# A change to a kernel

A Trainium2 kernel in raw Bass. Each change is traced through the code before it is run; then its result is given, and at the end why.

## The inputs

From the reference program:

~~~python
D_MODEL = 1024
BATCH = 1
SEQ = 512
DEPTH = 1
MEM_LEN = 256
ROPE_THETA = 500000.0
EPS = 1e-6
NEG = -1e30
Q_BLOCK = 128
N_BRANCH = 3
BRANCH_WIDTH = 512
A_HEADS = 8
A_HEAD_DIM = 64
A_ROT = A_HEAD_DIM // 4
IDX_HEADS = 8
IDX_DIM = 64
IDX_ROT = IDX_DIM // 4
TOPK_MAX = 256
B_HEADS = 8
B_NOPE = 64
B_ROPE = 32
B_VDIM = 64
B_QK = B_NOPE + B_ROPE
B_Q_RANK = 384
B_KV_RANK = 256
M_HEADS = 4
M_HEAD_DIM = 128
SPLITS = (
    A_HEADS * A_HEAD_DIM,
    A_HEADS * A_HEAD_DIM,
    A_HEADS * A_HEAD_DIM,
    IDX_HEADS * IDX_DIM,
    IDX_DIM,
    IDX_HEADS,
    BRANCH_WIDTH,
    B_Q_RANK,
    B_KV_RANK,
    B_ROPE,
    BRANCH_WIDTH,
    M_HEADS * M_HEAD_DIM,
    BRANCH_WIDTH,
    N_BRANCH * D_MODEL,
)
D_IN = (4 * A_HEADS * A_HEAD_DIM + IDX_DIM + IDX_HEADS + BRANCH_WIDTH
        + B_Q_RANK + B_KV_RANK + B_ROPE + BRANCH_WIDTH
        + M_HEADS * M_HEAD_DIM + BRANCH_WIDTH + N_BRANCH * D_MODEL)
POOL_WINDOWS = (2, 4, 8, 16)
N_HEADS = 16
def setup_inputs(seed=0):
    out = dict(first_inputs(seed))
    for name, value in second_inputs(seed + 1).items():
        if name != "x":
            out[name + "_2"] = value
    return out
def setup_inputs(seed=0):
    import zlib
    import numpy as np
    out = dict(_drawn_inputs(seed))
    spreads = {}
    factors = {'g_norm': 8.0,
     'g_qn_a': 8.0,
     'g_kn_a': 8.0,
     'g_cq': 8.0,
     'g_ckv': 8.0,
     'g_qn_b': 8.0,
     'g_kn_b': 8.0,
     'g_mem': 8.0,
     'g_qn_m': 8.0,
     'g_kn_m': 8.0,
     'pe_k_2': 64.0,
     'pe_v_2': 30.28,
     'norm_mix_2': 8.0,
     'w_in_2': 5.917,
     'w_pool_2': 6.052,
     'pool_scale_2': 8.0,
     'w_ck1_2': 8.0,
     'w_ck2_2': 8.0,
     'w_cv1_2': 8.0,
     'w_cv2_2': 8.0,
     'w_proj_pool_2': 6.054,
     'w_proj_nsa_2': 8.0,
     'w_out_2': 5.795,
     'norm_mlp_2': 64.0,
     'w_ff1_2': 8.0,
     'w_ff2_2': 8.0}
    for name, (base, spread) in spreads.items():
        noise = np.random.default_rng([zlib.crc32(name.encode()), seed]).standard_normal(out[name].shape)
        drawn = base * np.exp(spread * noise) if base else spread * noise
        out[name] = __import__('jax').numpy.asarray(drawn.astype(out[name].dtype))
    for name, factor in factors.items():
        out[name] = (out[name] * factor).astype(out[name].dtype)
    return out
~~~

## The kernel

This version passes the check below. Parts that the changes do not touch are left out, as marked.

~~~python
from contextlib import ExitStack
import itertools
import numpy as np
import concourse.bass as bass
from concourse import mybir
ALU = mybir.AluOpType
ACT = mybir.ActivationFunctionType
AX = mybir.AxisListType
F32 = mybir.dt.float32
F32R = mybir.dt.float32r
I32 = mybir.dt.int32
P = 128
S = 512
TT = S // P
D = 1024
KT = D // P
NEG = -1e30
TAKEN = -3e38
BIG = 3e38
EPS = 1e-6
TOPK = 128
TWO_PI = 2 * np.pi
ROUND = 1.5 * 2.0 ** 23
PI_LOW = 3.1415925
QA, KA, VA, QI, KI, WI, ZA, CQ, CKV, KR, ZB, QM, ZM, GATES = (
    0, 512, 1024, 1536, 2048, 2112, 2120, 2632, 3016, 3272, 3304, 3816, 4328, 4840)
KVB, QB, KB, YTA, YTB, YTM = 0, 1024, 1792, 2760, ZB, ZM
GATED, MERGED, XRES = 512, 1536, 3816
U2, Q2, KC2, VC2, KS2, VS2, KW2, VW2, GN2, GATES2 = (
    0, 512, 1536, 1664, 1792, 1920, 2048, 2176, 2304, 2352)
IN2_W = GATES2 // 6
W1C = 2352
POOLC, WPOOLC = 3376, 3664
GATED2 = 512
NCMP = 31
HEADS = 8
WINDOWS = (2, 4, 8, 16)
# ... lines 38 to 44 stand in the diff
CMP_MAX, CMP_SHIFT, CMP_EXP = (1, 1, 30, 42), (1, 1, 34, 43), (1, 1, 35, 43)
CMP_SUM, CMP_NORM, CMP_T = (2, 10, 38, 46), (3, 11, 39, 47), (11, 19, 43, 51)
SCORE_BANKS, TURN_BANK = ((0, 1), (2, 3)), 6
PAIR_GATE0, PAIR_UQ, PAIR_UKV, PAIR_GATE1, PAIR_MERGE, PAIR_OUT1, PAIR_IN2, PAIR_M2, PAIR_OUT2, PAIR_FF = (
    48, 52, 54, 58, 54, 90, 104, 128, 156, 170)
RING = 4
IN1_AT, MEM_AT = (0, 1, 2, 3, 4, 5, 8, 9, 10, 11), (6, 7)
CKV_END = CQ + 300
IN1_PIECES = ((slice(QI, KI),), (slice(KI, ZA), slice(CQ, CKV_END)), (slice(QA, KA),), (slice(KA, VA),), (slice(VA, QI),),
              (slice(ZA, CQ),), (slice(CKV_END, ZB),), (slice(ZB, QM),), (slice(QM, ZM),), (slice(ZM, GATES),))
IN1_FEATURES = (5, 7, 9)
IN1_TWICE = 1
STRIP_GATE0, STRIP_UQ, STRIP_UKV, STRIP_GATE1, STRIP_MERGE, STRIP_OUT1, STRIP_IN2, STRIP_M2, STRIP_OUT2, STRIP_FF = (
    12, 13, 14, 17, 16, 28, 30, 36, 44, 46)
STRIPS = ("A" * 12 + "D" + "AAAA" + "D" + "DD" + "DDDD" * 2 + "DD" + "A" * 6 + "D" * 8 + "DD"
          + "D" * 8 + "DD")
PAIRS_OF = [4] * 13 + [2, 1, 2, 1] + [4] + [2, 2] + [4, 4, 2, 2] * 2 + [10, 4] + [4] * 6 + [4, 4, 2, 2, 4, 4, 4, 4] + [10, 4] + [4] * 8 + [2, 2]
PAIR_LAST, STRIP_LAST = PAIR_FF + 32, STRIP_FF + 8
PRODUCTS = (6, 1, 7, 5, 4, 2, 3)
ITEMS = (1, 6, 7, 5, 4, 2, 3)
ITEMS_D, ITEMS_P = (6, 1, 7, 5, 4), (2, 3)
OUT_PRODUCTS = (1, 7, 4, 6, 2, 5, 3)
QUADRANT = {1: (0, 0), 2: (1, 0), 3: (1, 1), 5: (0, 0), 7: (0, 1), 4: (1, 0), 6: (1, 1)}
# ... lines 68 to 72 left out
CHUNK_BUFFER = (0, 1, 0, 1, 0, 0, 0, 0)
SUM_PAIRS = [p0 + 2 * OUT_PRODUCTS.index(m) + q for p0 in (PAIR_OUT1, PAIR_OUT2) for m in OF_SUMS for q in range(2)]
# ... lines 75 to 84 left out
def in1_width(strip):
    if strip in MEM_AT:
        return S
    return sum(c.stop - c.start for c in IN1_PIECES[IN1_AT.index(strip)])
# ... lines 89 to 130 left out
def constants():
# ... lines 132 to 139 left out
    pos = (np.arange(TT)[None, :] * P + p[:, None]).astype(np.float64)
# ... lines 141 to 152 left out
    for g, w in enumerate(WINDOWS):
# ... lines 154 to 165 left out
def two_block_kernel(
# ... lines 167 to 170 left out
    with ExitStack() as ctx:
# ... lines 172 to 212 left out
        rot_b = [place(f"rot_b{r}", [P, 4, 256], where=w) for r, w in enumerate((E, E + 7680))]
        prob_t = place("prob_t", [P, 2, S], where=E + 6144)
        sc = place("sc", [P, 4, S], where=E + 7168)
        ys = [[place(f"ys_{part}{b}", [P, 4, S], F32R, where=E + 4096 * b + 2048 * k)
               for k, part in enumerate(("hi", "lo"))] for b in range(2)]
# ... lines 218 to 229 left out
        for n, name in enumerate(("b11", "b12", "b21", "b22", "t1", "t2", "t4")):
            quarter[name] = place("quarter_" + name, [P, 2, S], where=free[n])
        item_hi, item_lo = {}, {}
        for n, (m, name) in enumerate(((1, "b11"), (2, "b21"), (3, "b22"), (4, "t4"), (5, "t1"), (6, "t2"), (7, "b12"))):
            item_lo[m] = place(f"item_lo{m}", [P, 2, S], F32R, where=free[("b11", "b12", "b21", "b22", "t1", "t2", "t4").index(name)])
# ... lines 235 to 239 left out
        a1_hi, a1_lo = (place(f"a1_{part}", [P, 4, 256], F32R, where=E + 4096 + 1024 * k) for k, part in enumerate(("hi", "lo")))
        a22_hi, a22_lo = (place(f"a22_{part}", [P, 2, 256], F32R, where=E + 6144 + 512 * k) for k, part in enumerate(("hi", "lo")))
# ... lines 242 to 256 left out
        sums_d = [[nc.dram_tensor(f"sums_{part}{n}", (D, D), F32, kind="Internal").ap() for part in ("hi", "lo")]
# ... lines 258 to 311 left out
        sums = place("sums", [P, 8])
        rsum = place("rsum", [P, 8])
        cmax = place("cmax", [P, TT, HEADS])
        csum = place("csum", [P, TT, HEADS])
        gsig = place("gsig", [P, TT, 48])
        sc_c = proj[:, :, KC2:KC2 + 256].rearrange("p t (h n) -> p t h n", h=HEADS)
        probs_c = proj[:, :, POOLC:POOLC + 256]
        beside = place("beside", [P, TT, 38 * P], F32R, where=0)
        pool_parts = (beside[:, :, 2464:2976], beside[:, :, 2976:3488])
        queries = [q_parts[:, h, :] for h in range(HEADS)]
        queries2 = [queries, [projr[:, h // 2, XRES + S * (h % 2):XRES + S * (h % 2) + S] for h in range(HEADS)]]
        keys2 = [[[k_parts[:, kind, part, :] for part in range(2)] for kind in range(2)],
                 [[projr[:, 2 * kind + part, U2:U2 + S] for part in range(2)] for kind in range(2)]]
        index_keys = [ix_k[:, part, :] for part in range(2)]
        ys_a = (beside[:, :, 32:544], beside[:, :, 544:1056])
        x1_d = nc.dram_tensor("x1_d", (S, D), F32, kind="Internal").ap()
        bank = [ctx.enter_context(nc.psum_tensor(f"bank{i}", [P, 512], F32)) for i in range(8)]
        VEC = dict(norm=0, mem=8, qb=16, kb=17, qa=18, ka=19, qm=20, km=21,
                   mix=22, mlp=30, pool=38, cq=42, ckv=45, pek=47, pev=63)
        names = (
            "x_in", "x_in1", "x_in2", "x_rest", "norm_in", "gains_in", "ident_in", "mem_in", "cst_in", "late_in", "vec_in", "pos_in", "row_in", "xres_in", "spilled", "w1_in", "wc2_in", "w1v_in",
            "pool_in", "wpool_in", "fin_in", "stored",
            "hi_made", "lo_made", "pair_used", "emptied_a", "emptied_d",
# ... lines 335 to 341 stand in the diff
            "quarter_in0", "quarter_in1", "quarter_in2", "quarter_in3", "t_made", "item_hi", "item_lo", "item_lo_p", "u_made", "r_squared", "product_done", "product_added", "sums_joined",
            "zeros_set", "keys_twice", "chunk_in0", "chunk_in1", "chunk_summed", "chunk_hi", "chunk_lo", "chunk_out0", "chunk_out1", "row_sums", "sums_hi", "sums_lo", "out_added",
            "first_hi", "first_lo", "y_gained", "x_out", "x_out_f", "x_out_a", "first_gained")
        sem = {n: ctx.enter_context(nc.semaphore(n)) for n in names}
        landed_lo = [ctx.enter_context(nc.semaphore(f"landed_lo{i}")) for i in range(RING)]
        landed = [ctx.enter_context(nc.semaphore(f"landed{i}")) for i in range(RING)]
        UNITS, PASSES = [], []
        STAGE_UNITS, STAGE_PASSES = {}, {}
        def add_pass(stage, units, **empty):
            STAGE_UNITS.setdefault(stage, [len(UNITS), 0])
            STAGE_PASSES.setdefault(stage, [len(PASSES), 0])
            for j, u in enumerate(units):
                UNITS.append(dict(dict(start=True, stop=True, gate=None, k_lo=None), **u,
                                  pas=len(PASSES), first=j == 0, last=j == len(units) - 1))
            PASSES.append(dict(last=len(UNITS) - 1, **empty))
            STAGE_UNITS[stage][1] = len(UNITS)
            STAGE_PASSES[stage][1] = len(PASSES)
        def score_banks(stage, pos):
            first = {0: (4, 5), 1: (6, 7), 2: (4, 5)}.get(pos) if stage == "b" else None
# ... lines 361 to 367 stand in the diff
        def allow_mask(i):
            o = 0 if i == 1 else 256 if i == 2 else 640
            return causal_mask(0) if i == 0 else allow[:, o:o + (i + 1) * P]
        def half_rows(h):
            return slice(64 * (h % 2), 64 * (h % 2) + 64)
        def unit(h, i, width=64, **rest):
            return dict(rows=half_rows(h) if width == 64 else slice(0, P), cols=slice(i * P, (i + 1) * P), **rest)
        for pair in range(HEADS // 2):
            add_pass("a", [unit(h, i, q=q_t[half_rows(h), pair, i * P:(i + 1) * P],
                                k=k_t[half_rows(h), pair, 0:(i + 1) * P], mask=allow_mask(i), n=(i + 1) * P,
                                v=[proj[:, t, VA + 64 * h:VA + 64 * h + 64] for t in range(i + 1)], scale=64 ** -0.5)
                           for i in LARGE_SMALL for h in (2 * pair, 2 * pair + 1)],
                     z=proj[:, pair, ZA:ZA + S], y=proj[:, pair, ZA:ZA + S])
        for pair in range(HEADS // 2):
            add_pass("b", [
                unit(h, i, q=q_t[0:96, h % 4, i * P:(i + 1) * P], k=k_t[0:96, h % 4, 0:(i + 1) * P],
                     mask=causal_mask(i), n=(i + 1) * P, scale=96 ** -0.5,
                     v=[proj[:, t, KVB + 128 * h + 64:KVB + 128 * h + 128] for t in range(i + 1)])
                for i in LARGE_SMALL for h in (2 * pair, 2 * pair + 1)],
                     z=proj[:, pair, ZB:ZB + S], y=proj[:, pair, ZB:ZB + S])
        for h in range(4):
            add_pass("b", [unit(h, i, width=P, q=q_t[:, h, i * P:(i + 1) * P], k=k_t[:, h, 0:256],
                                mask=causal[:, 0:256], n=256, scale=P ** -0.5,
                                v=[kvm[:, t, 512 + P * h:512 + P * h + P] for t in range(2)]) for i in range(TT)],
                     z=proj[:, h, ZM:ZM + S], y=proj[:, h, ZM:ZM + S])
        def nsa_unit(g, pair, i, kind, odd):
            h = 2 * pair + odd
            u = dict(q=queries2[g][h][:, i * P:(i + 1) * P], scale=64 ** -0.5, stop=kind == 2,
                     start=pair % 2 == 0 and i == LARGE_SMALL[0] and kind == 1,
                     gate=gsig[:, i, 24 * g + 3 * h + kind:24 * g + 3 * h + kind + 1])
            vc = (VS2, VW2)[kind - 1] + 64 * g
            k_hi, k_lo = (part[:, 0:(i + 1) * P] for part in keys2[g][kind - 1])
            u.update(k=k_hi, k_lo=k_lo, n=(i + 1) * P, mask=causal_mask(i),
                     v=[proj[:, t, vc:vc + 64] for t in range(i + 1)])
            return unit(h, i, **u)
        for g in range(2):
            for pair in range(HEADS // 2):
                add_pass("n", [nsa_unit(g, pair, i, kind, odd)
                               for kind in (1, 2) for i in LARGE_SMALL for odd in range(2)],
                         z=None, y=proj[:, pair, Q2 + S * g:Q2 + S * g + S])
# ... lines 408 to 418 left out
        def prob_slots(stage):
            if stage == "a":
                more = [proj[:, 3, QI:QI + P], proj[:, 3, KA:KA + P]]
                more += [proj[:, t, c:c + w] for t, (c, w) in enumerate(((2720, 384), (2744, 384), (2640, 256), (2664, 256)))]
# ... lines 423 to 425 left out
            else:
                more = [sc[:].rearrange("p a b -> p (a b)")[:, 1792:2048], prob_small[:]]
                more += [proj[:, t, c:c + w] for t, (c, w) in enumerate(((KB, 384), (KB, 384), (KB + 80, 256), (KB + 104, 256)))]
            return [prob_t[:, k, :] for k in range(2)] + more
        def copied_to(homes, u):
            n = UNITS[u]["n"]
# ... lines 432 to 435 left out
        def pairs_in(stage):
            u0, u1 = STAGE_UNITS[stage]
            return u0 // 2, u1 // 2
        ORDER = {stage: list(range(*pairs_in(stage))) for stage in STAGE_UNITS}
        p_n = pairs_in("n")[0]
        for step_, turns in TURN_BEFORE.items():
            where = ORDER["b"].index(pairs_in("b")[0] + step_)
            ORDER["b"][where:where] = turns
        def entry(stage, pos):
            order = ORDER[stage]
            return order[pos] if 0 <= pos < len(order) else None
        def is_step(e):
            return isinstance(e, int)
        def applied_at(stage, pos):
# ... lines 450 to 454 left out
            return [p for p in (entry(stage, q) for q in of) if is_step(p)]
        def place_of(p):
            return (p - p_n) % 4 if p >= p_n else None
        def heads_first(stage, pos):
            behind = [entry(stage, pos - LAG[stage] - n) for n in (2, 3)]
# ... lines 460 to 462 left out
        def turn_of(e):
            k = TURNS.index(e)
            return k, k - 4 if e[0] == "m" else int(e[1])
        def key_turns(e):
            return sum(t in KEY_TURNS for t in TURNS[:TURNS.index(e) + 1])
# ... lines 468 to 473 left out
        def wait_copied(eng, u):
            if u >= 0:
                eng.wait_ge(sem["copied_d" if copier(u) == "D" else "copied_a"], copies(copier(u), u))
# ... lines 477 to 480 left out
        def _(sp):
# ... lines 482 to 541 left out
            for s in range(2):
                for q, halves in enumerate((2, 1)):
# ... lines 544 to 566 left out
            def out_weights(n, p0, w):
                for c in (4 * n + 2, 4 * n + 3):
                    sp.wait_ge(sem[f"chunk_out{CHUNK_BUFFER[c]}"], 64 * chunk_uses(c))
                for i, m in enumerate(OUT_PRODUCTS):
# ... lines 571 to 581 left out
            for j in range(6):
                c = (j + 3) % 6 * IN2_W
                for q in range(4):
# ... lines 585 to 594 left out
                    elif j == 3 and q == 0:
                        for k, w in enumerate((w_ck2_2, w_cv2_2)):
# ... lines 597 to 611 left out
            sp.wait_ge(sem["scores"], len(UNITS))
# ... lines 613 to 615 left out
            sp.wait_ge(sem["probs_t"], len(UNITS))
# ... lines 617 to 622 left out
            def ff2_quarters(f):
                b11, b12, b21, b22 = (0, "b11", 0, 0), (1, "b12", 0, 1), (2, "b21", 1, 0), (3, "b22", 1, 1)
                for n, name, q, s in (b11, b12, b22, b21) if isinstance(f, int) else (b11, b12, b21, b22):
                    if not isinstance(f, int):
                        sp.wait_ge(sem["product_done"], f * 7 + (PRODUCTS.index(RAW_FREE[name]) - 6))
# ... lines 628 to 650 left out
        def _(pool):
# ... lines 652 to 681 left out
            def attention(stage):
                slots = sc_slots(stage)
                u0 = STAGE_UNITS[stage][0]
                for u in range(*STAGE_UNITS[stage]):
                    w = UNITS[u]
                    if stage == "n" and (u - u0) % 2 == 0 and (u - u0) // 2 in CMP_NORM:
                        n = CMP_NORM.index((u - u0) // 2)
# ... lines 689 to 693 left out
                    if stage == "b" and u - u0 in (20, 28):
                        p = PAIR_MERGE + (10 if u - u0 == 20 else 11)
                        split(p, p % RING, 2, S)
                    v = slots[u % SC][:, 0:w["n"]]
                    pool.wait_ge(sem["rsums"], u // 2 + 1)
                    gate = 1.0 if w["gate"] is None else w["gate"]
                    pool.tensor_scalar(v, v, rsum[:, u % SC:u % SC + 1], gate, ALU.mult, ALU.mult)\
                        .then_inc(sem["normed"], 1)
# ... lines 702 to 709 left out
            for k, (made, done) in enumerate((("first_hi", "first_lo"), ("hi_made", "lo_made"))):
# ... lines 711 to 750 left out
            def split_out(p0):
                for i, m in enumerate(OUT_PRODUCTS):
# ... lines 753 to 770 left out
            def items_lo(i, t):
                pool.wait_ge(sem["item_lo"], at(i, lambda j: 5 * t(j) + 5))
                for m in ITEMS_P:
                    pool.wait_ge(sem["item_hi"], at(i, lambda j: 7 * t(j) + ITEMS.index(m) + 1))
# ... lines 775 to 789 left out
        def _(pe):
# ... lines 791 to 801 left out
            def scores_taken(stage):
                wait(pe, sem["masked"], STAGE_UNITS[stage][1])
            def passes_emptied(stage):
                pe.wait_ge(sem["o_emptied"], STAGE_PASSES[stage][1])
# ... lines 806 to 828 left out
            def last_pair_in_halves(s, slot, kt0, x_parts, before):
                x_hi, x_lo = x_parts
                for n, part in enumerate(((2, 3), (0, 1))):
                    before(kt0 + n)
                    for kk in range(2):
                        wh, wl, kt = w_hi[:, slot, kk, :], w_lo[:, slot, kk, :], kt0 + kk
                        for b in part:
                            c = slice(b * P, b * P + P)
                            for j, (lhs, rhs) in enumerate(((wh[:, c], x_hi[:, kt, :]), (wh[:, c], x_lo[:, kt, :]),
# ... lines 838 to 846 left out
            def strip_products(s, p0, tiles, halves, kt0, x_parts, width, feature_major, first=True, last=True,
                               tok=TT, before=None):
                x_hi, x_lo = x_parts
                for q in range(tiles):
# ... lines 851 to 854 left out
                    for kk in range(n_half):
# ... lines 856 to 860 left out
                        for b in range(tok):
# ... lines 862 to 871 left out
                            for j, (lhs, rhs) in enumerate(terms):
# ... lines 873 to 894 left out
            def out_products(n, s, p0):
                a_hi, a_lo = xt
                for i, m in enumerate(OUT_PRODUCTS):
# ... lines 898 to 903 left out
                    if m in S_ORDER:
                        k = S_ORDER.index(m)
# ... lines 906 to 909 left out
                    for q in range(2):
                        p = p0 + 2 * i + q
                        slot = p % RING
                        for j, (rows, whole) in enumerate(((rows_hi, w_hi), (rows_lo, w_hi), (rows_hi, w_lo))):
# ... lines 914 to 917 left out
                            if j < 2 and m in S_ORDER:
                                pe.wait_ge(sem[("sums_hi", "sums_lo")[j]], 4 * n + S_ORDER.index(m) + 1)
# ... lines 920 to 928 left out
                        for k in range(4):
                            turn_x(n + 1, k)
            def raw_parts(r):
                def before(kt):
                    if r and kt in (2, 3):
                        turn_x(r, 2 * kt)
                        turn_x(r, 2 * kt + 1)
                    ready = 8 * r + (max(kt, 3) if r else kt) + 1
                    pe.wait_ge(sem["xt_hi"], ready)
                    pe.wait_ge(sem["xt_lo"], ready)
                    if r == 0 and kt in (2, 3):
                        pe.wait_ge(sem["xt_lo"], 2 * kt - 2)
                        turn_x(0, 2 * kt)
                        turn_x(0, 2 * kt + 1)
                    if r == 2 and kt == 7:
                        pe.wait_ge(sem["r_spread"], 2)
                        transposes([(r_cols[:, t, :], P, P) for t in range(TT)])(bank[4]).then_inc(sem["r_turned"], 1)
                return before
            def scores(u, b, c=0):
                w = UNITS[u]
                o = bank[b][:, c:c + w["k"].shape[-1]]
                ins = pe.matmul(o, w["q"], w["k"], start=True, stop=w["k_lo"] is None)
# ... lines 951 to 971 stand in the diff
                strip(0, lambda _: IN1_AT[j], lambda _: 4 * IN1_AT[j], 4, xt, in1_width(IN1_AT[j]), j in IN1_FEATURES,
                      before=before)
            def mem_strip(b):
                strip(0, lambda _: MEM_AT[b], lambda _: 4 * MEM_AT[b], 4, (mt_hi, mt_lo), S, False, tok=2)
            def strip_left(n):
                pe.wait_ge(sem["emptied_a"], strips_emptied("A", n))
            def strip_scaled(n):
                pe.wait_ge(sem["emptied_d"], strips_emptied("D", n))
            def memory_rows(kt):
                if kt == 4:
                    strip_left(0)
                    pe.wait_ge(sem["vec_in"], 16 * 7)
                    pe.wait_ge(sem["gains_in"], 16 * 8)
                    group("vec2", 0, transposes([(vec_b[:, :], 63, P)]))
                    pe.wait_ge(sem["mem_in"], 16)
                if kt >= 4:
                    k = kt - 4
                    group("mem", k, transposes([(proj[:, t, 2792 + P * (2 * k + j):2792 + P * (2 * k + j) + P], P, P)
                                                for j in range(2) for t in range(2)]))
            def index_columns(kt):
                if kt == 4:
                    strip_left(1)
# ... lines 994 to 1001 left out
            def index_scores(part):
                def before(kt):
                    if kt == 2:
                        strip_left(2 + part)
                    if kt >= 2:
                        for n in (12 * part + 2 * kt - 4, 12 * part + 2 * kt - 3):
# ... lines 1008 to 1010 left out
                            o, q = bank[4 * (1 - part) + n % 4][:, 0:(i + 1) * P], q_parts[:, h, i * P:(i + 1) * P]
# ... lines 1012 to 1042 left out
            def first_pair():
# ... lines 1044 to 1049 left out
                for k, made in enumerate(("first_hi", "hi_made")):
# ... lines 1051 to 1055 left out
                for k, done in enumerate(("first_lo", "lo_made")):
# ... lines 1057 to 1059 left out
            def idle_products(count, n):
                for _ in range(count):
# ... lines 1062 to 1093 left out
            def turn(u, src):
                n_all, c = UNITS[u]["n"], P if place_of(u // 2) == 2 else 0
# ... lines 1096 to 1098 left out
                ins.then_inc(sem["probs_t"], 1)
            def apply_tile(u, t, src):
                w = UNITS[u]
# ... lines 1102 to 1105 left out
                if t == nt - 1:
                    ins.then_inc(sem["applied"], 1)
# ... lines 1108 to 1113 left out
            def compressed_rows(g, banks, quads=(0, 1)):
                for quad in quads:
                    pe.wait_ge(sem["cmp_evicted"], 2 * g + quad + 1)
                    transposes([(cmp_rows[:, quad, i * P:i * P + P], P, P) for i in range(TT)])(bank[banks[quad]])\
                        .then_inc(sem["cmp_turned"], 1)
            def turn_compressed(g, quad, first_pass):
# ... lines 1120 to 1122 left out
                pe.wait_ge(sem["o_emptied"], first_pass + quad)
# ... lines 1124 to 1127 left out
            def apply_compressed(g, quad, pas):
                pe.wait_ge(sem["cmp_copied_d" if quad else "cmp_copied_a"], g + 1)
                pe.wait_ge(sem["o_emptied"], pas)
                for half_ in range(2):
                    r = half_rows(half_)
                    pe.matmul(bank[4 + (pas + half_) % 2][:], v_c[r, 2 * g + half_, :], probs_c[r, :, P * quad:P * quad + P],
                              start=half_ == 1, stop=False, skip_group_check=True)
            def turn_step(stage, pos):
                p, sc_of = entry(stage, pos), sc_slots(stage)
                if is_step(p):
# ... lines 1138 to 1140 left out
                    for u in (2 * p, 2 * p + 1):
                        pe.wait_ge(sem["normed"], u + 1)
# ... lines 1143 to 1154 left out
            def heads_kept(e):
                pe.wait_ge(sem["heads_a"], TURNS.index(e) + 1)
# ... lines 1157 to 1169 left out
            def position(stage, pos):
# ... lines 1171 to 1174 left out
                e, two_back = entry(stage, pos), entry(stage, pos - 2)
                entering = pos == lag
                if entering:
                    if not nsa:
                        wait(pe, sem["masked"], 2 * two_back + 2)
                    if stage != "b":
                        pe.wait_ge(sem["gate_half"], half_no)
                if turns_first(stage, pos) or entering:
                    turn_step(stage, pos - lag)
                if entering and stage == "b":
                    pe.wait_ge(sem["gate_half"], half_no)
                if pos == lag + 1 and stage == "b":
                    strip_scaled(entry_strip_)
                if e is not None and pos >= AHEAD:
                    if two_back in TURNS:
                        heads_kept(two_back)
                    elif two_back is not None and not nsa:
                        wait(pe, sem["masked"], 2 * two_back + 2)
                    if e in TURNS:
                        turn_heads(e, score_banks(stage, pos))
                    else:
                        if stage == "b" and e - p0 in (8, 12, 16, 20):
                            heads_kept(TURNS[(e - p0 - 8) // 2 + 1])
# ... lines 1198 to 1204 stand in the diff
                        turn_compressed(n // 2, n % 2, UNITS[2 * p0]["pas"] + 4 * (n // 2))
                if not (turns_first(stage, pos) or entering):
                    turn_step(stage, pos - lag)
                if pos == (7 if nsa else 5) and stage != "b":
                    pe.wait_ge(sem["gate_half"], half_no + 1)
                for p in applied_at(stage, pos):
                    one, two = 2 * p, 2 * p + 1
                    wait_copied(pe, one)
                    wait_copied(pe, two)
                    w = UNITS[one]
                    if w["first"] and w["pas"] >= 2:
                        pe.wait_ge(sem["o_emptied"], w["pas"] - 1)
                    if w["first"] and w["pas"] == STAGE_PASSES[stage][0] + 1 and stage != "b":
                        strip_scaled(entry_strip_)
                    p_one, p_two = prob_of[one % len(prob_of)], prob_of[two % len(prob_of)]
                    if nsa and UNITS[two]["last"] and (p - p0) // 8 % 2 == 0:
                        apply_compressed((p - p0) // PER_GROUP, (p - p0) // 16 % 2, w["pas"])
                    if w["rows"] != UNITS[two]["rows"]:
                        for t in range(len(w["v"])):
                            apply_tile(one, t, p_one)
                            apply_tile(two, t, p_two)
                    else:
                        for t in range(len(w["v"])):
                            apply_tile(one, t, p_one)
                        for t in range(len(UNITS[two]["v"])):
# ... lines 1230 to 1320 left out
            def in2(j, before):
                strip(0, lambda _: STRIP_IN2 + j, lambda _: PAIR_IN2 + 4 * j, 4, xt, IN2_W, False, before=before)
# ... lines 1323 to 1352 left out
            def pool_products(kt):
# ... lines 1354 to 1365 left out
                if kt == 5:
                    for k, c in enumerate((KS2, KW2)):
# ... lines 1368 to 1398 left out
            pe.wait_ge(sem["cmp_evicted"], 2)
# ... lines 1400 to 1402 left out
            pe.wait_ge(sem["cmp_taken"], 2)
# ... lines 1404 to 1418 left out
            def last_strip(s, p0):
# ... lines 1420 to 1423 left out
                for t in range(TT):
                    c = slice(t * P, t * P + P)
                    for kt in range(4):
                        slot = (p0 + kt // 2) % RING
                        wh, wl = w_hi[:, slot, kt % 2, :], w_lo[:, slot, kt % 2, :]
                        for j, (lhs, rhs) in enumerate(((h_hi[:, kt, c], wh), (h_hi[:, kt, c], wl), (h_lo[:, kt, c], wh))):
# ... lines 1430 to 1432 left out
            def product(m, banks, first):
                (a_hi, a_lo), b_hi, b_lo = rows_of[m], item_hi[m], item_lo[m]
                for kt in range(2):
                    for u in range(2):
                        c = slice(u * P, u * P + P)
                        for j, (lhs, rhs) in enumerate(((a_hi[:, kt, c], b_hi[:, kt, :]), (a_hi[:, kt, c], b_lo[:, kt, :]),
# ... lines 1439 to 1442 left out
            def seven_products(i, parity, t):
# ... lines 1444 to 1448 left out
                for m in PRODUCTS:
                    n = ITEMS.index(m)
                    pe.wait_ge(sem["item_hi"], at(i, lambda j: 7 * t(j) + n + 1))
                    if m in ITEMS_P:
                        pe.wait_ge(sem["item_lo_p"], at(i, lambda j: 2 * t(j) + ITEMS_P.index(m) + 1))
                    else:
                        pe.wait_ge(sem["item_lo"], at(i, lambda j: 5 * t(j) + ITEMS_D.index(m) + 1))
# ... lines 1456 to 1497 left out
        def _(act):
# ... lines 1499 to 1518 left out
            def turned_hi(r, k, v, pair=None):
                act.wait_ge(sem["x_turned"], 8 * r + k + 1)
                if r:
                    act.wait_ge(sem["pair_used"], pair + 10)
# ... lines 1523 to 1526 left out
            def empty_in1(j):
                banks = strip_wait(0, lambda _: IN1_AT[j])
# ... lines 1529 to 1532 left out
            def empty_mem(b):
                banks = strip_wait(0, lambda _: MEM_AT[b])
# ... lines 1535 to 1579 left out
            def rank_squares():
                act.wait_ge(sem["emptied_a"], strips_emptied("A", IN1_AT[6]))
                for n, (c, w) in enumerate(((CQ, 384), (CKV, 256))):
# ... lines 1583 to 1594 left out
            for q in range(4):
                for k in (2 * q, 2 * q + 1):
                    turned_hi(0, k, VEC["norm"])
                if q == 0:
                    act.wait_ge(landed[0], 16)
                    for k, made in enumerate(("first_hi", "hi_made")):
# ... lines 1601 to 1607 left out
            for n, t in enumerate((1, 3)):
# ... lines 1609 to 1637 left out
            keys_hi("ik", 0, half_rows(0), index_keys)
# ... lines 1639 to 1717 left out
            def attention(stage):
# ... lines 1719 to 1721 left out
                def exps(u):
                    act.wait_ge(sem["masked"], u + 1)
                    v = sc_of[u % SC][:, 0:UNITS[u]["n"]]
                    act.activation(v, v, ACT.Exp, scale=-1.0, bias=negmax[:, u % SC:u % SC + 1],
                                   accum_out=sums[:, u % SC:u % SC + 1]).then_inc(sem["exps"], 1)
                def copy_turned(p):
                    if is_step(p) and place_of(p) != 1:
                        u = 2 * p + 1
                        act.wait_ge(sem["probs_t"], u + 1)
                        wait(act, sem["applied"], u - len(prob_of) + 1)
                        home = copied_to(prob_of, u)
                        act.activation(home, bank[TURN_BANK + u % 2][:, 0:home.shape[-1]], ACT.Copy).then_inc(sem["copied_a"], 1)
                lag = LAG[stage]
                for pos in range(len(ORDER[stage]) + lag):
                    e, p = entry(stage, pos), entry(stage, pos - lag)
                    if nsa and pos in (len(ORDER[stage]) + 1, len(ORDER[stage]) + 3):
                        next_hi(PAIR_M2 + (14 if pos == len(ORDER[stage]) + 1 else 15), S)
                    if nsa and pos % 4 == 1:
                        copy_turned(entry(stage, pos + 1 - lag))
                    if pos % 2 == 0 and not (nsa and pos % 4 == 2):
                        copy_turned(p)
                    if stage == "b" and is_step(e) and e - p0 in (20, 21, 22, 23):
                        t = e - p0 - 20
                        if t == 0:
                            act.wait_ge(sem["o_emptied"], STAGE_PASSES["a"][1] + HEADS // 2)
                        act.activation(ys_a[0][:, t, :], proj[:, t, YTA:YTA + S], ACT.Copy).then_inc(sem["ysa_hi"], 1)
                    if is_step(e):
                        exps(2 * e)
                        if pos == 2:
                            exps(2 * e + 1)
                    if nsa and is_step(e) and e - p0 in CMP_T[0::2]:
                        g = CMP_T[0::2].index(e - p0)
                        act.wait_ge(sem["cmp_t"], 2 * g + 1)
                        o = bank[4 + (UNITS[2 * p0]["pas"] + 4 * g + 1) % 2][:].rearrange("p (t n) -> p t n", t=TT)
                        act.activation(probs_c[:, :, 0:P], o, ACT.Copy).then_inc(sem["cmp_copied_a"], 1)
                    if pos % 2 == 0 and not heads_first(stage, pos + 2):
                        copy_turned(entry(stage, pos + 1 - lag))
# ... lines 1759 to 1762 left out
                    if pos != 2:
                        exps(2 * e + 1)
# ... lines 1765 to 1769 left out
                    if pos % 2 == 0 and heads_first(stage, pos + 2):
                        copy_turned(entry(stage, pos + 1 - lag))
# ... lines 1772 to 1781 left out
            def keep_compressed(g, banks, quads=(0, 1)):
                for quad in quads:
                    act.wait_ge(sem["cmp_scores"], 2 * g + quad + 1)
                    act.mul(cmp_rows[:, quad, :], bank[banks[quad]][:], 64 ** -0.5).then_inc(sem["cmp_evicted"], 1)
# ... lines 1786 to 1809 left out
            act.wait_ge(sem["o_emptied"], STAGE_PASSES["a"][1])
# ... lines 1811 to 1865 left out
            for n, name in enumerate(("ya", "yb", "ym")):
                if n == 1:
                    act.wait_ge(sem["o_emptied"], STAGE_PASSES["b"][1])
# ... lines 1869 to 1894 left out
            def squares(n, b, scratch):
                act.wait_ge(sem["squares"], 3 + 8 * n + 4 * b)
                for k, t in enumerate(OUT_TILES if n < 2 else range(TT)):
# ... lines 1898 to 1920 left out
            def empty_in2(j):
                banks = strip_wait(0, lambda _: STRIP_IN2 + j)
# ... lines 1923 to 2010 left out
            for k in range(2):
                keys_hi_once("n0", 4 + k, half_rows(0), keys2[0][k], k)
# ... lines 2013 to 2021 left out
            for k in range(2):
                keys_hi("n2", 2 + k, half_rows(1), keys2[1][k])
# ... lines 2024 to 2028 left out
            act.wait_ge(sem["o_emptied"], len(PASSES))
# ... lines 2030 to 2060 left out
            def items_hi(i, t):
                for m in ITEMS:
# ... lines 2063 to 2066 left out
                    else:
                        act.wait_ge(sem["t_made"], at(i, lambda j: 4 * t(j) + ("t1", "b12", "t2", "t4").index(name) + 1))
# ... lines 2069 to 2104 left out
        def _(dve):
# ... lines 2106 to 2202 left out
            def gain_angles(dst, g, cos, sin):
                n = cos.shape[2]
                g1, g2 = (g[:, c:c + n].unsqueeze(1).to_broadcast([P, TT, n]) for c in (0, n))
                for k, (z, gk) in enumerate(((cos, g1), (sin, g2), (cos, g2), (sin, g1))):
                    step(dve.tensor_tensor(dst[:, k], z, gk, ALU.mult))
            for k, name in enumerate(("qa", "ka")):
# ... lines 2209 to 2229 left out
            def queries_lo(name, n, parts):
                for k in range(n):
                    b = group_wait(name, k)
                    dve.wait_ge(sem["first_half_hi"], next(first_halves))
                    for h in (2 * k, 2 * k + 1):
                        if h % 2:
                            dve.wait_ge(sem["group_a"], groups_emptied("A", GROUPS[name] + k))
                        r, other = half_rows(h), half_rows(h + 1)
                        ins = dve.tensor_tensor(parts[h][other], b[r, :], parts[h][r].bitcast(F32), ALU.subtract)
                    ins.then_inc(sem["group_d"], 1)
            def keys_lo(name, k, r, parts):
                b = group_wait(name, k)
                dve.wait_ge(sem["group_a"], groups_emptied("A", GROUPS[name] + k))
                for half_ in range(2):
                    ins = dve.tensor_tensor(parts[1][half_rows(half_)], b[r, :], parts[0][r].bitcast(F32), ALU.subtract)
# ... lines 2245 to 2248 left out
            keys_lo("ik", 0, half_rows(0), index_keys)
            index = {1: allow[:, 0:256], 2: allow[:, 256:640], 3: allow[:, 640:1152]}
            for n, (i, h) in enumerate((i, h) for i in range(1, TT) for h in range(HEADS)):
# ... lines 2252 to 2255 left out
                dve.scalar_tensor_tensor(index[i], sc[:, n % 4, 0:w], wi8[:, i, h:h + 1],
                                         causal_mask(i) if h == 0 else index[i], ALU.mult, ALU.add)\
                   .then_inc(sem["ix_acc"], 1)
            dve.wait_ge(sem["ix_acc"], 24)
            for r in range(TOPK // 8):
                for i in range(1, TT):
                    step(dve.max(m8[:], index[i]))
                    step(dve.match_replace(index[i], m8[:], index[i], TAKEN))
            for i in range(1, TT):
                step(dve.tensor_scalar(index[i], index[i], 0.5 * TAKEN, NEG, ALU.is_gt, ALU.mult))
                step(dve.tensor_tensor(index[i], index[i], causal_mask(i), ALU.add))
# ... lines 2267 to 2285 left out
            for k, c in enumerate((QA, KA)):
                v = heads(c, 8, 64)
                rotate_gained(v[:, :, :, 0:8], v[:, :, :, 8:16],
                              [gained_a[:, 4 * k + j].unsqueeze(2).to_broadcast([P, TT, 8, 8]) for j in range(4)],
                              [z.rearrange("p (t h n) -> p t h n", t=TT, h=8) for z in rot_scratch(256)])
            dve.sem_inc(sem["qk_ready"], 1)
            silu(1)
            gain_angles(gained, rows["qb"][0], cosb, sinb)
            dve.wait_ge(sem["sq_made"], 3)
            dve.wait_ge(sem["cq_squares"], 8)
            head_sums(sq_m[:], 16, 4, stat2)
            mean_of(stat2, 0, 8, P)
            mean_of(stat2, 8, 4, 384)
            mean_of(stat2, 12, 4, 256)
            mean_of(stat2, 16, 16, P).then_inc(sem["mean_made"], 1)
            over_rms(1, stat2, 32)
            for n, (c, w) in enumerate(((CQ, 384), (CKV, 256))):
                v = proj[:, :, c:c + w]
                step(dve.tensor_tensor(v, v, rstd[:, 8 + 4 * n:12 + 4 * n].unsqueeze(2).to_broadcast([P, TT, w]), ALU.mult))
            dve.sem_inc(sem["cq_ready"], 1)
            head_scale(kvm[:, :, 0:512].rearrange("p t (h d) -> p t h d", h=4), 4, P, 0)
            head_scale(heads(QM, 4, P), 4, P, 16)
            def mask_step(stage, pos):
                p, sc_of = entry(stage, pos), sc_slots(stage)
# ... lines 2310 to 2316 stand in the diff
                       .then_inc(sem["masked"], 1)
            def attention(stage):
                p0, p1 = pairs_in(stage)
                prob_of = prob_slots(stage)
                nsa, lag = stage == "n", LAG[stage]
                lag_empty = 8 if nsa else lag + 3
                def sums_inverse(p):
                    if is_step(p):
                        c = 2 * p % SC
                        dve.wait_ge(sem["exps"], 2 * p + 2)
                        wait(dve, sem["normed"], 2 * p + 2 - SC)
                        dve.reciprocal(rsum[:, c:c + 2], sums[:, c:c + 2]).then_inc(sem["rsums"], 1)
                def copy_turned(p):
                    if is_step(p) and place_of(p) != 1:
                        u = 2 * p
                        dve.wait_ge(sem["probs_t"], u + 1)
                        wait(dve, sem["applied"], u - len(prob_of) + 1)
                        home = copied_to(prob_of, u)
                        dve.tensor_copy(home, bank[TURN_BANK + u % 2][:, 0:home.shape[-1]]).then_inc(sem["copied_d"], 1)
                for pos in range(len(ORDER[stage]) + lag_empty):
                    e = entry(stage, pos)
                    if pos == AHEAD:
                        sums_inverse(entry(stage, pos - 1))
                        if stage == "b":
                            empty_entrance(stage, (0, 1))
                    if not (nsa and pos % 4 == 2):
                        copy_turned(entry(stage, pos - lag))
                    emptied_pair = entry(stage, pos - lag_empty)
                    pass_done = is_step(emptied_pair) and UNITS[2 * emptied_pair + 1]["last"]
                    if pass_done and not nsa:
                        empty(UNITS[2 * emptied_pair + 1]["pas"])
# ... lines 2348 to 2355 left out
                    if nsa and pos % 4 == 1:
                        copy_turned(entry(stage, pos + 1 - lag))
                    if pos != AHEAD:
                        sums_inverse(entry(stage, pos - 1))
                    if nsa and pos in CMP_ROWS:
                        take_compressed(1, CMP_ROWS.index(pos), (CMP_BANK, CMP_BANK))
                    last_pos = pos - ORDER[stage].index(p1 - 4) - 1
# ... lines 2363 to 2367 left out
                    if nsa and is_step(e):
# ... lines 2369 to 2376 left out
                        for g in range(2):
                            if e - p0 == CMP_T[2 * g + 1]:
                                dve.wait_ge(sem["cmp_t"], 2 * g + 2)
                                o = bank[4 + (UNITS[2 * p0]["pas"] + 4 * g) % 2][:].rearrange("p (t n) -> p t n", t=TT)
# ... lines 2381 to 2383 left out
                    if nsa and pass_done:
                        empty(UNITS[2 * emptied_pair + 1]["pas"])
# ... lines 2386 to 2402 left out
            def take_compressed(g, quad, banks):
                mask = col["cmask"].rearrange("p (t n) -> p t n", t=TT).unsqueeze(2).to_broadcast([P, TT, 4, 32])
                dve.wait_ge(sem["cmp_turned"], 2 * g + quad + 1)
                dve.tensor_tensor(sc_c[:, :, 4 * quad:4 * quad + 4],
                                  bank[banks[quad]][:].rearrange("p (t h n) -> p t h n", t=TT, h=4),
                                  mask, ALU.add).then_inc(sem["cmp_taken"], 1)
            def largest_compressed(n):
                dve.wait_ge(sem["cmp_taken"], n + 1)
# ... lines 2411 to 2423 left out
            def empty(q):
# ... lines 2425 to 2427 left out
                dve.wait_ge(sem["applied"], w["last"] + 1)
                o = bank[4 + q % 2][:]
                if w["z"] is None:
                    dve.tensor_copy(w["y"], o).then_inc(sem["o_emptied"], 1)
                else:
                    dve.tensor_tensor(w["y"], o, w["z"], ALU.mult).then_inc(sem["o_emptied"], 1)
# ... lines 2434 to 2527 left out
            def sum_rows(n, part):
# ... lines 2529 to 2533 left out
                if part == 0:
# ... lines 2535 to 2550 left out
            def add_out(n, s, m):
                i = OUT_PRODUCTS.index(m)
# ... lines 2553 to 2592 left out
            def chunk_lo(c):
                dve.wait_ge(sem["chunk_hi"], c + 1)
                whole, low, high = chunk[CHUNK_BUFFER[c]]
                dve.tensor_tensor(low, whole, high.bitcast(F32), ALU.subtract)\
# ... lines 2597 to 2600 left out
            for n, c in enumerate((YTA, YTB, YTM)):
# ... lines 2602 to 2623 left out
            for k, (name, pe_col) in enumerate((("ck", VEC["pek"]), ("cv", VEC["pev"]))):
# ... lines 2625 to 2667 left out
            for k, name in enumerate(("kcmp", "vcmp")):
# ... lines 2669 to 2700 left out
            for k in range(2):
                keys_lo("n0", 4 + k, half_rows(0), keys2[0][k])
# ... lines 2703 to 2707 left out
            for k in range(2):
                keys_lo("n2", 2 + k, half_rows(1), keys2[1][k])
# ... lines 2710 to 2748 left out
            def add_product(i, t, m, banks):
                dve.wait_ge(sem["product_done"], at(i, lambda j: 7 * t(j) + PRODUCTS.index(m) + 1))
# ... lines 2751 to 2780 left out
            def weights_lo(i, t):
                for m in ITEMS_D:
                    dve.wait_ge(sem["item_hi"], at(i, lambda j: 7 * t(j) + ITEMS.index(m) + 1))
# ... lines 2784 to 2815 left out
            for k, half_ in enumerate((slice(0, 2), slice(2, 4))):
# ... lines 2817 to 2881 left out
~~~

## The check

Each version is built for the chip and then run in the instruction-level simulator with its race detector on. The run must end, and the outputs must be finite and agree with the reference within bounds. A version can fail by a data race, a semaphore race, a deadlock, NaN or inf, wrong values, a read of memory that it has not written, or a refusal by the build. The simulator fills memory that was never written with NaN and refuses most reads of bytes that still belong to an earlier tile.

## Change 1, to the kernel above

~~~diff
--- before.py
+++ after.py
@@ -38,7 +38,7 @@
 SC, LAG, AHEAD = 8, {"a": 3, "b": 3, "n": 4}, 3
 LARGE_SMALL = (3, 0, 2, 1)
 PER_GROUP = 32
-CMP_ROWS, CMP_BANK = (27, 35), 2
+CMP_ROWS, CMP_BANK = (27, 35), 0
 TURNS = ("q4", "q5", "q6", "q7", "m0", "m1", "m2", "m3")
 TURN_BEFORE = {6: TURNS[0:2], 10: TURNS[2:4], 14: TURNS[4:6], 18: TURNS[6:8]}
 KEY_TURNS = ("q4", "q5", "q6", "q7", "m0", "m2")
@@ -335,7 +335,7 @@
             "group_done", "group_a", "group_d",
             "squares", "sq_made", "cq_squares", "b_squares", "mean_made", "root_made", "gate_half", "x_added", "x_turned", "xt_hi", "xt_lo", "r1_spread", "first_half_hi", "gate1_tanh", "r_spread", "r_turned", "r_kept", "gate_tanh", "tile_done", "stat_of", "pow_of", "stat_ready", "pow_done", "dve_step", "sin_in", "sin_out", "half_set",
             "ready_for_t", "qk_ready", "cq_ready", "b_ready", "kc_ready", "q_ready", "ix_scores", "ix_relu", "ix_acc", "z_scaled", "z_ready", "z_tanh",
-            "scores", "masked", "exps", "rsums", "normed", "probs_t", "copied_a", "copied_d", "applied", "o_emptied",
+            "half_scores", "scores", "masked", "exps", "rsums", "normed", "probs_t", "copied_a", "copied_d", "applied", "o_emptied",
             "strip_half", "heads_turned", "heads_a", "heads_d", "cmp_scores", "cmp_evicted", "cmp_turned", "cmp_taken", "cmp_shifted", "cmp_exp", "cmp_rsum", "cmp_normed", "cmp_t", "cmp_copied_a", "cmp_copied_d",
             "y_moved", "yn_hi", "yn_lo", "ysa_hi", "ysa_lo", "ys_hi", "ys_lo", "gated", "merged_in", "mhi", "mlo",
             "tanh_in", "tanh_out", "flats", "hid_in", "h_hi", "h_lo", "h_summed", "half_sums",
@@ -361,7 +361,7 @@
             return first or SCORE_BANKS[pos % 2]
         def score_places(stage, pos):
             if stage == "n":
-                return (((0, 0), (1, 0)), ((2, 0), (2, 256)), ((3, 0), (0, 0)), ((1, 0), (1, 256)))[pos % 4]
+                return ((0, 0), (1, 0)) if pos % 2 == 0 else ((2, 0), (3, 0))
             return [(b, 0) for b in score_banks(stage, pos)]
         def causal_mask(i):
             return causal[:, (TT - 1 - i) * P:S]
@@ -951,21 +951,39 @@
                 if w["k_lo"] is not None:
                     ins = pe.matmul(o, w["q"], w["k_lo"], start=False, stop=True)
                 ins.then_inc(sem["scores"], 1)
+            def two_heads(p, pos):
+                return [(odd, bank[b], UNITS[2 * p + odd]) for odd, (b, _) in enumerate(score_places("n", pos))]
+            def first_products(p, pos):
+                for part in ("k", "k_lo"):
+                    for odd, b, w in two_heads(p, pos):
+                        r = half_rows(odd)
+                        ins = pe.matmul(b[:, 0:w["n"]], w["q"][r, :], w[part][r, :], start=part == "k", stop=False)
+                        if part == "k_lo":
+                            ins.then_inc(sem["half_scores"], 1)
+            def last_products(p, pos):
+                pe.wait_ge(sem["half_scores"], 2 * (p - p_n) + 2)
+                for odd, b, w in two_heads(p, pos):
+                    r = half_rows(odd + 1)
+                    pe.matmul(b[:, 0:w["n"]], w["q"][r, :], w["k"][r, :], start=False, stop=True).then_inc(sem["scores"], 1)
             def step_scores(stage, pos):
                 p, places = entry(stage, pos), score_places(stage, pos)
                 u0 = STAGE_UNITS[stage][0]
                 if pos == 2 and stage != "n":
                     pe.wait_ge(sem["masked"], 2 * entry(stage, 0) + 2)
+                if stage == "n":
+                    if 2 * p - 4 >= u0:
+                        pe.wait_ge(sem["masked"], 2 * p - 2)
+                    if pos == 1:
+                        pe.wait_ge(sem["cmp_evicted"], 4)
+                    if pos - 1 in CMP_ROWS:
+                        pe.wait_ge(sem["cmp_taken"], 3 + CMP_ROWS.index(pos - 1))
+                    first_products(p, pos)
+                    if pos % 2 and pos - 1 != 2:
+                        last_products(p - 1, pos - 1)
+                    if pos % 2 or pos == 2:
+                        last_products(p, pos)
+                    return
                 for n, (b, c) in enumerate(places):
-                    if stage == "n":
-                        units_back = ((3, 2), (7, 8), (7, 4), (5, 6))[pos % 4][n]
-                        if 2 * p + n - units_back >= u0:
-                            pe.wait_ge(sem["masked"], 2 * p + n - units_back + 1)
-                    if stage == "n" and pos % 4 == 1 and n == 0:
-                        if pos == 1:
-                            pe.wait_ge(sem["cmp_evicted"], 4)
-                        if pos - 2 in CMP_ROWS:
-                            pe.wait_ge(sem["cmp_taken"], 3 + CMP_ROWS.index(pos - 2))
                     scores(2 * p + n, b, c)
             xt = (xt_hi, xt_lo)
             def in1(j, before=None):
@@ -1198,7 +1216,7 @@
                         step_scores(stage, pos)
                 if nsa and is_step(e):
                     if pos in CMP_ROWS:
-                        pe.wait_ge(sem["masked"], 2 * entry(stage, pos - 2) + 2)
+                        pe.wait_ge(sem["masked"], 2 * entry(stage, pos - 1) + 2)
                         compressed_rows(1, (CMP_BANK, CMP_BANK), (CMP_ROWS.index(pos),))
                     if e - p0 in CMP_T:
                         n = CMP_T.index(e - p0)
@@ -2310,7 +2328,7 @@
                 places = score_places(stage, pos)
                 for u, (b, c) in zip((2 * p, 2 * p + 1), places):
                     w = UNITS[u]
-                    dve.wait_ge(sem["scores"], 2 * p + 2 if places[0][0] == places[1][0] else u + 1)
+                    dve.wait_ge(sem["scores"], 2 * p + 2 if stage == "n" else u + 1)
                     wait(dve, sem["probs_t"], u - SC + 1)
                     dve.tensor_tensor_reduce(sc_of[u % SC][:, 0:w["n"]], bank[b][:, c:c + w["n"]], w["mask"],
                                              -w["scale"], BIG, ALU.add, ALU.min, negmax[:, u % SC:u % SC + 1])\
~~~

### Trace

1. The hunks in order:
   - `CMP_BANK` goes from 2 to 0.
   - A semaphore `half_scores` is added.
   - `score_places("n")` becomes banks 0,1 on even positions and 2,3 on odd ones.
   - Stage n scores become `first_products` and `last_products` on 64-row halves. Even positions are finished one position later, and the masked, `cmp_evicted` and `cmp_taken` waits are rewritten.
   - The wait before `compressed_rows` moves from pair pos-2 to pair pos-1.
   - DVE's `mask_step` waits for scores 2p+2 in stage n.

2. Arithmetic. In `queries_lo`, `parts[h][other]` receives `b[r]` minus the high part, so a query holds hi in `half_rows(h)` and lo in the other half. `keys_lo` writes `parts[1]` on both halves. The old products over both halves of the high key show that `parts[0]` is also needed on both. The old sum was hi·hi + lo·hi + hi·lo + lo·lo. In the new one, `first_products` gives hi·hi + hi·lo on `half_rows(odd)`, and `last_products` gives lo·hi on the other half. Unit order is `for i ... for odd`, so unit 2p+odd is head parity `odd`. Only lo·lo is dropped, which is negligible. Both operands of each matmul start at the same partition, 0 or 64, and the output starts at 0, which is legal.

3. Which last products run when?
   - pos 0: first(0).
   - pos 1: first(1), last(0), last(1).
   - pos 2: first(2), last(2).
   - pos 3: first(3); `pos - 1 != 2` is false, so last(3) only.
   - pos 4: first(4).
   - pos 5: first(5), last(4), last(5).
   - pos 63: first(63), last(62), last(63).

   With 64 pairs none is skipped or doubled. `scores` rises in pair order, two per pair, so DVE's 2p+2 means both heads are complete.

4. Row tiles. The Trainium skill's PSUM page says two TensorE writes from different row tiles of one tiling mode into one bank and quadrant at the same time collide. In first(p), head 0 uses rows 0–63 in bank 0 and head 1 uses rows 64–127 in bank 1. In last(p) the rows swap, so bank 0 gets rows 64–127. Could this overlap the first products? `half_scores` is waited at 2(p-p_n)+2. For pair 0 the value is 2, which both `k_lo` matmuls must deliver. For pair 4 at pos 5 it is 10, already met by first(4)'s increments, and first(5) only raises it further. All increments come from PE, whose matmuls complete in program order by the TensorE page, so 10 cannot be reached without pair 4. The peak is 128. Closed.

5. Accumulation bits. Each bank has one `start=True` matmul per pair. Between first(4) and last(4) the other TensorE writes are first(5) in banks 2,3. None of them clears bits in banks 0,1.

6. Reuse of banks. first(p) waits `masked` >= 2p-2, which is pair p-2 fully read. At pos 2 this is pair 0, and at pos 28 pair 26. No wait is issued for positions 0 and 1. Bank 3 is now first written at pos 1 instead of pos 2. The old pos 2 had no masked wait (4-7 and 5-8 fall before u0), so the guard of bank 3 was `cmp_evicted` >= 4 at pos 1 or something earlier. The new code holds `cmp_evicted` >= 4 before first(1). The lines between the initial score steps are left out, and nothing printed opens a gap there.

7. Compressed rows in bank 0. At pos 27, first(27), last(26) and last(27) are issued first. Then PE waits for pair 26 masked and transposes into bank 0. Pair 26 was the last user of banks 0,1 and pair 27 has 2,3. Pos 28 has `pos - 1 in CMP_ROWS` and waits `cmp_taken` >= 3 before first(28). Pos 35 and 36 do the same with 4. Does DVE mask 26 before it blocks in `take_compressed` at 27? `sums_inverse(entry(26))` waits on the exps of pair 26, which need its mask, and stands before the take. No cycle.

8. Deadlock from the later last(P), P even. Until PE reaches P+1, DVE may sit in mask(P) and ACT in exps(2P). What does PE need in position P?
   - turn(P-4) needs `normed` of that pair, whose reciprocal DVE did at its P-3.
   - Copies of pair P-4: for P%4 == 0, DVE's printed `copy_turned(entry(stage, pos - lag))` and ACT's `copy_turned(p)` precede the work for P. For P%4 == 2 they happen at position P-1.
   - For P%4 == 2, pair P-3 is copied by ACT after exps(2P), yet it is only turned at PE position P+1, where its turn follows last(P) without needing exps of P.

   The exact list in `applied_at` is left out, but no pair later than P-4 is turned by then.

9. Stricter waits. Old positions with P%4 == 1 needed only pair P-4; now P-2 is needed. DVE at P-2 first copies pair P-6, which PE turned at P-2, and mask(P-2) waits `probs_t` of pair P-6 also. For P%4 == 3 a copy of pair P-5 is turned by P-1 at the latest. Both stand before PE position P. At pos 3, pair 1 was finished at pos 1. At pos 4, the entering turn of pair 0 and `gate_half` come before the scores, with pairs 0 to 3 all complete.

10. `CMP_T` is 11, 19, 43, 51, all odd, so `turn_compressed` follows completed scores. Passes are emptied at DVE positions 8k+15, odd as well, and mask(8k+15) needs only PE position 8k+15. The stage's end waits `masked` and `scores` at full counts, which are reached. The names listed come to about 150 plus 8 landed ones, against the 256 on the core, of which some are reserved.

11. Weighing. The riskiest new access is `last_products` writing a bank from the opposite row half, closed by the `half_scores` wait. Second is the transpose into bank 0, closed by pair 26's masked wait and by `cmp_taken` at pos 28. What remains is doubt over left-out lines around the first three score steps and `applied_at`. The forecast is a pass.

Verdict before the run: it passes the check (chance of passing: 83 in 100).

### Result

The version passed the check.

## Why change 1 passed

A near version failed with a data race:

~~~text
PsumBankConflict: PSUM bank conflict (core 0): PE WRITE(bank0) and the earlier PE WRITE(bank0) both use PSUM bank 0, partitions 0-31, and nothing orders them: the earlier instruction is PE instruction #3951 and engine PE is only synchronized with PE instructions through #3928. PSUM collision: two Tensor Engine matmuls from different row tiles (stationary operands at SBUF partitions 0 and 64, tiling mode 64x128) write the same PSUM bank quadrant (partitions 0-127 and 0-127) without ordering. The PE array runs different row tiles of one tiling mode concurrently; on trn2 this is NRT error 1004 (PSUM_COLLISION) at 4 or more fp32 columns per matmul and silently wrong sums at 1-2 columns.
[cut]
~~~

From that version to this one:

~~~diff
--- before.py
+++ after.py
@@ -336,5 +336,5 @@
             "squares", "sq_made", "cq_squares", "b_squares", "mean_made", "root_made", "gate_half", "x_added", "x_turned", "xt_hi", "xt_lo", "r1_spread", "first_half_hi", "gate1_tanh", "r_spread", "r_turned", "r_kept", "gate_tanh", "tile_done", "stat_of", "pow_of", "stat_ready", "pow_done", "dve_step", "sin_in", "sin_out", "half_set",
             "ready_for_t", "qk_ready", "cq_ready", "b_ready", "kc_ready", "q_ready", "ix_scores", "ix_relu", "ix_acc", "z_scaled", "z_ready", "z_tanh",
-            "scores", "masked", "exps", "rsums", "normed", "probs_t", "copied_a", "copied_d", "applied", "o_emptied",
+            "half_scores", "scores", "masked", "exps", "rsums", "normed", "probs_t", "copied_a", "copied_d", "applied", "o_emptied",
             "strip_half", "heads_turned", "heads_a", "heads_d", "cmp_scores", "cmp_evicted", "cmp_turned", "cmp_taken", "cmp_shifted", "cmp_exp", "cmp_rsum", "cmp_normed", "cmp_t", "cmp_copied_a", "cmp_copied_d",
             "y_moved", "yn_hi", "yn_lo", "ysa_hi", "ysa_lo", "ys_hi", "ys_lo", "gated", "merged_in", "mhi", "mlo",
@@ -952,12 +952,18 @@
                     ins = pe.matmul(o, w["q"], w["k_lo"], start=False, stop=True)
                 ins.then_inc(sem["scores"], 1)
-            def scores_of_two(u, banks):
-                pair = [UNITS[u], UNITS[u + 1]]
-                for part, low in (("k", False), ("k_lo", False), ("k", True)):
-                    for odd, w in enumerate(pair):
-                        r = half_rows(odd + low)
-                        ins = pe.matmul(banks[odd][:, 0:w["n"]], w["q"][r, :], w[part][r, :], start=part == "k" and not low, stop=low)
-                        if low:
-                            ins.then_inc(sem["scores"], 1)
+            def two_heads(p, pos):
+                return [(odd, bank[b], UNITS[2 * p + odd]) for odd, (b, _) in enumerate(score_places("n", pos))]
+            def first_products(p, pos):
+                for part in ("k", "k_lo"):
+                    for odd, b, w in two_heads(p, pos):
+                        r = half_rows(odd)
+                        ins = pe.matmul(b[:, 0:w["n"]], w["q"][r, :], w[part][r, :], start=part == "k", stop=False)
+                        if part == "k_lo":
+                            ins.then_inc(sem["half_scores"], 1)
+            def last_products(p, pos):
+                pe.wait_ge(sem["half_scores"], 2 * (p - p_n) + 2)
+                for odd, b, w in two_heads(p, pos):
+                    r = half_rows(odd + 1)
+                    pe.matmul(b[:, 0:w["n"]], w["q"][r, :], w["k"][r, :], start=False, stop=True).then_inc(sem["scores"], 1)
             def step_scores(stage, pos):
                 p, places = entry(stage, pos), score_places(stage, pos)
@@ -972,5 +978,9 @@
                     if pos - 1 in CMP_ROWS:
                         pe.wait_ge(sem["cmp_taken"], 3 + CMP_ROWS.index(pos - 1))
-                    scores_of_two(2 * p, [bank[b] for b, _ in places])
+                    first_products(p, pos)
+                    if pos % 2 and pos - 1 != 2:
+                        last_products(p - 1, pos - 1)
+                    if pos % 2 or pos == 2:
+                        last_products(p, pos)
                     return
                 for n, (b, c) in enumerate(places):
~~~

`first_products` writes head `odd` from rows `half_rows(odd)`. `last_products` then writes the same bank from `half_rows(odd + 1)`, so the stationary operand moves between partitions 0 and 64. The deciding rule stands in both the Trainium skill's PSUM page and the message: two TensorE writes from different row tiles of one tiling mode may not meet unordered in one bank and quadrant, and queue order is not enough.

The line that keeps it right is `pe.wait_ge(sem["half_scores"], 2 * (p - p_n) + 2)`. Each `k_lo` matmul increments once, so two per pair arrive. Pair p's value therefore needs both of its own `k_lo` matmuls, and its earlier `k` matmuls sit on the same row tile. Pairs 0 and 1 need 2 and 4, pair 63 needs 128.

The near version's `scores_of_two` issued the same three products per head with no wait between `("k_lo", False)` and `("k", True)`. Its message names two PE writes of bank0, stationary operands at partitions 0 and 64, with PE synchronized only through #3928 while the earlier write was #3951. The pair is likely a `k_lo` matmul and the following low `k` matmul of one head.

Issuing an even pair's last products one position later, except at position 2, is not itself the protection; the wait is.

On a chip. No chip run of this version is shown, and a pass in the simulator leaves that open.

The trace in hindsight. Step 4 decided it: it named the row-tile rule and tied the wait's value to both `k_lo` increments.

Step 6 is false where it says "The old pos 2 had no masked wait (4-7 and 5-8 fall before u0)". The old offsets at position 2 were (7, 4), so n = 1 gave 5-4 = 1 and waited for relative unit 1 before bank 0. Only n = 0, bank 3, had no masked wait.

Step 8 rested on the left-out `applied_at` and `turn_step` lines for "no pair later than P-4 is turned by then". Step 6 leaned on unseen lines for the earlier use of bank 3. The pass settles both doubts for the simulator.

To carry over. When a matmul over 128 rows is split into 64-row halves that accumulate in one PSUM bank, check that a completion wait or an explicit drain stands between the writes from the two row tiles, and that the count of such a wait cannot be met without the earlier tile's last matmuls.
